# A change to a kernel

A Trainium2 kernel in Tile. Each change is traced through the code before it is run; then its result is given, and at the end why.

## The inputs

From the reference program:

~~~python
D_MODEL = 1024
BATCH = 1
SEQ = 1024
DEPTH = 2
CHUNK = 64
POOL_WINDOWS = (2, 4, 8, 16)
POOL_GROUPS = len(POOL_WINDOWS)
D_POOL = D_MODEL // 2
POOL_GW = D_POOL // POOL_GROUPS
D_CONV = D_MODEL // 2
CONV_WIDTH = 31
D_IN_EVEN = D_POOL + 2 * D_CONV
D_MIX_EVEN = D_POOL + D_CONV
SGU_LEN = 2 * CHUNK
SGU_HEADS = 4
D_SGU = D_MODEL
SGU_HD = D_SGU // SGU_HEADS
D_FF = 2816
FFN_CONV_WIDTH = 3
N_EVEN = (DEPTH + 1) // 2
N_ODD = DEPTH // 2
EPS = 1e-6
kernel_name = "pool_conformer_sgu_convffn_hybrid"
_first_inputs = setup_inputs
~~~

The reference program's inputs, by name, type and shape:

~~~text
x: float32 [1, 1024, 1024]
ev_w_in: float32 [1, 1024, 1536]
ev_pool_w: float32 [1, 4, 128, 128]
ev_pool_scale: float32 [1, 512]
ev_conv_w: float32 [1, 31, 512]
ev_conv_b: float32 [1, 512]
ev_cn_g: float32 [1, 512]
ev_cn_b: float32 [1, 512]
ev_w_out: float32 [1, 1024, 1024]
od_w_in: float32 [1, 1024, 2048]
od_vn_g: float32 [1, 1024]
od_vn_b: float32 [1, 1024]
od_w_s: float32 [1, 4, 128, 128]
od_b_s: float32 [1, 4, 128]
od_w_out: float32 [1, 1024, 1024]
ffn_w_up: float32 [2, 1024, 5632]
ffn_conv_w: float32 [2, 3, 5632]
ffn_conv_b: float32 [2, 5632]
ffn_w_down: float32 [2, 2816, 1024]
mix_norm_g: float32 [2, 1024]
ffn_norm_g: float32 [2, 1024]
final_norm_g: float32 [1024]
~~~

## The kernel

This version passes the check below. Parts that the changes do not touch are left out, as marked.

~~~python
# ... lines 1 to 4 stand in the diff
from concourse import mybir
from concourse._compat import with_exitstack
# ... lines 7 to 12 stand in the diff
P = 128
D = 1024
S = 1024
HS = S // 2
KT = D // P
DP = 512
WINDOWS = (2, 4, 8, 16)
CW = 31
DFF = 2816
NF = DFF // P
NB = 2
# ... lines 24 to 30 left out
NORM_LAG = ((8, 10), (6, 3), (7, 2), (0, 0))
# ... lines 32 to 34 left out
for _name, _w in (
    ("mix_g", 2 * KT),
    ("ffn_g", 2 * KT),
    ("fin_g", KT),
# ... lines 39 to 45 left out
    ("fconv_w", 2 * 3 * 2 * NF),
    ("fconv_b", 2 * 2 * NF),
):
    COLS[_name] = _n
    _n += _w
NCOLS = _n
@with_exitstack
def trunk_kernel(ctx: ExitStack, tc: tile.TileContext, a: dict, out: bass.AP):
    nc = tc.nc
# ... lines 55 to 68 stand in the diff
        return HS if h < 2 else HS // 2
    def half(h):
        lo = h * HS if h < 2 else HS + (h - 2) * HS // 2
        return slice(lo, lo + width(h))
    pend = []
    def later(n, fn):
        pend.append([n, fn])
    def tick(n=1):
        for p in pend:
            p[0] -= n
        while True:
            due = [p for p in pend if p[0] <= 0]
            if not due:
# ... lines 82 to 87 stand in the diff
    nc.vector.memset(ones, 1.0)
    mean_c = const.tile([P, 1], F32, name="mean_c")
    nc.vector.memset(mean_c, 1.0 / DP)
    mhalf = const.tile([P, 4], F32, name="mhalf")
    nc.vector.memset(mhalf, -0.5)
    inv_cnt = const.tile([P, 16], F32, name="inv_cnt")
    for t in range(16):
        nc.gpsimd.memset(inv_cnt[:, t : t + 1], 1.0 / (t + 1))
    table = const.tile([P, 1], F32, name="table")
    nc.scalar.activation(table, ones, AF.Sigmoid)
    g0 = const.tile([P, KT], F32, name="g0")
    nc.scalar.dma_start(g0, cols_d[:, COLS["mix_g"] : COLS["mix_g"] + KT])
    cols = const.tile([P, NCOLS], F32, name="cols")
    def col(name, i):
        c = COLS[name] + i
        return cols[:, c : c + 1]
    def split(src, H, L, leng=None):
# ... lines 105 to 115 stand in the diff
        return load_split(w_d, [P, KT, P], name, leng=leng)
    def mm3(outs, wH, wL, xs, first, last):
        for o, (xH, xL) in zip(outs, xs):
            nc.tensor.matmul(o, wH, xH, start=first, stop=False)
            nc.tensor.matmul(o, wH, xL, start=False, stop=False)
        for o, (xH, xL) in zip(outs, xs):
            nc.tensor.matmul(o, wL, xH, start=False, stop=last)
        tick(sum(o.shape[-1] for o in outs) / HS)
    def gemm_half(o, W, act, h, ks=range(KT)):
        for k in ks:
            mm3([o], W[0][:, k], W[1][:, k], [act[k][h]], k == 0, k == KT - 1)
    def gemm(W, act, name):
        pt = ps2(f"p_{name}")
        for k in range(KT):
            mm3(pt, W[0][:, k], W[1][:, k], act[k], k == 0, k == KT - 1)
        return pt
    def gemm_pair(Ws, act, name):
        pts = [[None, None] for _ in range(2)]
        for h in range(2):
            for i in range(2):
                pts[i][h] = ps(f"p_{name}{i}_{h}")
                gemm_half(pts[i][h], Ws[i], act, h)
        return pts
# ... lines 139 to 167 left out
    class Norm:
        def __init__(self, gname, goff, name, pool=npool, tags=("acc", "sq")):
            self.g, self.off, self.name, self.pool, self.tags = gname, goff, name, pool, tags
            self.acc = [{} for _ in range(4)]
        def feed(self, k, h, eng=nc.vector):
            n = f"{self.name}{k}{h}"
            acc = self.acc[h]
            sq = self.pool.tile([P, width(h)], F32, tag=self.tags[eng in acc], name=f"sq_{n}", bufs=2)
            nc.scalar.activation(sq, x[k][:, half(h)], AF.Square)
            if eng in acc:
                eng.tensor_tensor(acc[eng], acc[eng], sq, op=ALU.add)
            else:
                acc[eng] = sq
        def apply(self, h, fn, d0, d1):
            n = f"{self.name}{h}"
            def stats():
                st = ps(f"st_{n}")
                token_sums(st, list(self.acc[h].values()))
                r = rstd(st, width(h) // P, 1.0 / D, n)
                later(d1, lambda: fn(h, bcast(r, n)))
            later(d0, stats)
        def to(self, act):
            def fn(h, rb):
                for k in range(KT):
                    hf = npool.tile([P, HS], F32, tag="hf", name=f"hf_{self.name}{k}{h}", bufs=3)
                    nc.vector.scalar_tensor_tensor(
                        hf, x[k][:, half(h)], col(self.g, self.off + k), rb, op0=ALU.mult, op1=ALU.mult
                    )
                    H, L = act_half(act, k, h)
                    split(hf, H, L, nc.vector if k % 2 == 0 else nc.gpsimd)
            return fn
# ... lines 199 to 207 stand in the diff
                o = ps(f"po_{name}{h}{m}")
                for i, k in enumerate(order):
# ... lines 210 to 329 stand in the diff
            nc.gpsimd.memset(gl[c][:, :PAD], 0.0)
        y = [[None, None] for _ in range(4)]
        def conv(c, h, acc):
            def src(k):
                o = PAD + h * HS - (CW - 1 - k)
                return gl[c][:, o : o + HS]
            def w(k):
                return col("conv_w", c * CW + k)
            n = f"{c}{h}"
            nc.scalar.activation(acc, src(CW - 1), AF.Identity, bias=col("conv_b", c), scale=w(CW - 1))
            side = None
            for k in range(NSIDE[c]):
                pr = mp.tile([P, HS], F32, tag="pr" if k else "side", name=f"pr{n}_{k}", bufs=2)
                nc.scalar.activation(pr, src(k), AF.Copy, scale=w(k))
                if side is None:
                    side = pr
                else:
                    nc.gpsimd.tensor_tensor(side, side, pr, op=ALU.add)
            for k in range(CW - 2, NSIDE[c] - 1, -1):
                yield nc.vector.scalar_tensor_tensor(acc, src(k), w(k), acc, op0=ALU.mult, op1=ALU.add)
            if h == 0:
                y[c][0] = mp.tile([P, HS], F32, tag="y", name=f"y{c}0", bufs=4)
            else:
                y[c][1] = gl[c][:, PAD + HS :]
            nc.vector.tensor_tensor(y[c][h], acc, side, op=ALU.add)
        def convs(a_, b_, lead=0):
            runs = [conv(*i, ps("pc%d%d" % i)) for i in (a_, b_)]
            for step in range(lead):
                ins = next(runs[0])
            with tc.issue_after(ins.ins) if lead else nullcontext():
                while runs:
                    runs = [r for r in runs if next(r, None) is not None]
        n0 = [Norm("mix_g", 0, "n0"), Norm("mix_g", 0, "n0", mp, ("side", "pr"))]
        h0 = new_act(KT)
        rb = [mp.tile([P, HS], F32, tag="y", name=f"rb{h}", bufs=4) for h in range(2)]
        warm = ps("warm")
        for i in range(WARM):
            nc.tensor.matmul(warm[:, :P], ident, ident, start=True, stop=True)
# ... lines 368 to 375 stand in the diff
                ks = slice(lo, lo + step)
                nc.sync.dma_start(raw[:, ks], src[:, ks])
                last_split = split(raw[:, ks], W[0][:, ks], W[1][:, ks], nc.vector)
                if not h:
                    for k in range(lo, lo + step):
                        nc.sync.dma_start(x[k][:, half(0)], xT[k * P : (k + 1) * P, half(0)])
            if h:
                for k in range(KT):
                    nc.sync.dma_start(x[k][:, half(1)], xT[k * P : (k + 1) * P, half(1)])
        nc.scalar.dma_start(cols, cols_d)
        nc.sync.dma_start(pw, a["pool_w"].rearrange("g c d -> c g d"))
        for h in range(2):
            for k in range(KT):
                xk, g = x[k][:, half(h)], g0[:, k : k + 1]
                H, L = act_half(h0, k, h)
                made = nc.scalar.activation(H, xk, AF.Copy, scale=g)
                nc.vector.scalar_tensor_tensor(L, xk, g, H.bitcast(F32), op0=ALU.mult, op1=ALU.subtract)
        p0 = []
        def have_rb(h, p):
            nc.scalar.copy(rb[h], p)
            if h == 1:
                glu(0, *p0)
        for h in range(2):
            with tc.issue_after((made if h else last_split).ins):
                for k in range(KT):
                    n0[h].feed(k, h, nc.gpsimd if k % 2 and not h else nc.vector)
            n0[h].apply(h, have_rb, N0LAG[h], 3)
        def w_in(f):
            return wtile(a["ev_in"][f], f"win{f}")
        def glu(c, pv, pg):
            for h in range(2):
                g = gl[c][:, PAD + h * HS : PAD + (h + 1) * HS]
                nc.vector.tensor_tensor(g, pg[h], rb[h], op=ALU.mult)
                nc.scalar.activation(g, g, AF.Sigmoid)
                (nc.gpsimd if c else nc.vector).tensor_tensor(g, g, rb[h], op=ALU.mult)
                nc.vector.tensor_tensor(g, pv[h], g, op=ALU.mult)
        def val_gate(c):
            pv, pg = [gemm(w_in(f), h0, f"vg{f}") for f in (4 + c, 8 + c)]
            glu(c, pv, pg)
        ya = [None] * 4
        def pool_group(g, delay):
# ... lines 417 to 423 stand in the diff
                    nc.gpsimd.memset(u[:, :16], 0.0)
                else:
                    nc.vector.tensor_tensor(u[:, :16], pz[0][:, HS - 16 :], rb[0][:, HS - 16 :], op=ALU.mult)
                nc.vector.tensor_tensor(u[:, 16:], pz[h], rb[h], op=ALU.mult)
                s, width = u, 1
                while width < w:
                    t = npool.tile([P, n], F32, tag="acc", name=f"s{g}{h}_{width}")
                    lo = 16 - w + 2 * width
                    nc.gpsimd.tensor_tensor(t[:, lo:], s[:, lo:], s[:, lo - width : n - width], op=ALU.add)
                    s, width = t, 2 * width
                lo = 16
                if h == 0:
                    nc.gpsimd.tensor_tensor(s[:, 16 : 16 + w], s[:, 16 : 16 + w], inv_cnt[:, :w], op=ALU.mult)
                    lo += w
                nc.scalar.activation(s[:, lo:], s[:, lo:], AF.Copy, scale=1.0 / w)
                nc.gpsimd.tensor_tensor(pa[:, half(h)], s[:, 16:], u[:, 16:], op=ALU.subtract)
            def mix():
# ... lines 441 to 447 stand in the diff
                    nc.scalar.activation(H, p, AF.Copy, scale=sc)
                    nc.vector.scalar_tensor_tensor(L, p, sc, H.bitcast(F32), op0=ALU.mult, op1=ALU.subtract)
            later(delay, mix)
        yb = new_act(4)
        def ln(h, d):
            acc = None
            def center():
                nonlocal acc
                mb = ps(f"mb{h}")
                for c in range(4):
                    nc.tensor.matmul(mb, mean_c.broadcast_to([P, P]), y[c][h], start=c == 0, stop=c == 3)
                for c in range(4):
                    nc.vector.tensor_tensor(y[c][h], y[c][h], mb, op=ALU.subtract)
                    if c == 0:
                        acc = npool.tile([P, HS], F32, tag="acc", name=f"lacc{h}")
                        nc.scalar.activation(acc, y[c][h], AF.Square)
                    else:
                        sq = npool.tile([P, HS], F32, tag="sq", name=f"lsq{c}{h}", bufs=2)
                        nc.scalar.activation(sq, y[c][h], AF.Square)
                        nc.vector.tensor_tensor(acc, acc, sq, op=ALU.add)
                later(d[1], var)
            def var():
                st = ps(f"st_ln{h}")
                token_sums(st, [acc])
                r = rstd(st, 4, 1.0 / DP, f"ln{h}")
                later(d[2], lambda: swish(r))
            def swish(r):
                rb = bcast(r, f"ln{h}")
                for c in range(4):
                    yt = y[c][h]
                    b = col("cn_b", c)
                    nc.vector.scalar_tensor_tensor(yt, yt, col("cn_g", c), rb, op0=ALU.mult, op1=ALU.mult)
                    sg = npool.tile([P, HS], F32, tag="hf", name=f"ysg{c}{h}", bufs=3)
                    nc.scalar.activation(sg, yt, AF.Sigmoid, bias=b)
                    nc.vector.scalar_tensor_tensor(yt, yt, b, sg, op0=ALU.add, op1=ALU.mult)
                    H, L = act_half(yb, c, h)
# ... lines 484 to 490 stand in the diff
        def out_ya():
            for m in range(KT):
                if m % 2 == 0:
                    W = wout(m, slice(0, 4), f"evoa{m}")
                pt = ps2(f"poa{m}")
                for k in (3, 2, 1, 0):
                    mm3(pt, W[0][:, m % 2, k], W[1][:, m % 2, k], ya[k], k == 3, k == 0)
                for h in range(2):
                    nc.vector.tensor_tensor(x[m][:, half(h)], pt[h], x[m][:, half(h)], op=ALU.add)
        def out_yb(h):
            for m in range(KT):
                if m % 2 == 0:
                    W = wout(m, slice(4, 8), f"evob{m}{h}")
                o = ps(f"pob{m}{h}")
                for k in range(4):
# ... lines 506 to 512 stand in the diff
        pool_group(3, 40)
        val_gate(2)
        convs((1, 0), (1, 1))
        pool_group(2, 40)
        convs((2, 0), (2, 1))
        pool_group(1, 40)
        pool_group(0, 31)
        val_gate(3)
        convs((3, 0), (3, 1), LEAD)
        tick(1000)
        ln(0, LN0)
        out_ya()
        ln(1, LN1)
        out_yb(0)
# ... lines 527 to 539 stand in the diff
                out=ws, in_=ws, pattern=[[0, 4], [1, P]], compare_op=ALU.is_ge, fill=0.0, base=0,
                channel_multiplier=-1,
            )
            pt = ps("rows")
            nc.tensor.matmul(
                pt, ones.broadcast_to([P, P]), ws.rearrange("p a b -> p (a b)"), start=True, stop=True
            )
            for j in range(KT):
                q = slice(j // 2 * P, (j // 2 + 1) * P)
                nc.vector.scalar_tensor_tensor(
                    bias[:, j], pt[:, q], col("vn_b", j), bs[:, j // 2], op0=ALU.mult, op1=ALU.add
# ... lines 551 to 557 stand in the diff
        Ws = [wtile(a["od_u"][j], f"odu{j}") for j in range(2)]
        for j, pt in enumerate(gemm_pair(Ws, h2, "odu")):
            evict_u(j, pt)
        later(8, spatial_weights)
        for j in range(2, KT):
            evict_u(j, gemm(wtile(a["od_u"][j], f"odu{j}"), h2, f"odu{j}"))
        v = [[None, None] for _ in range(2)]
        def gate_in(h):
            for ch in range(2):
                pts = [ps(f"pv{h}{ch}_{i}") for i in range(4)]
                for k2 in range(4):
                    src = a["od_in"][k2 * 2 * P : (k2 + 1) * 2 * P, D + ch * HS : D + (ch + 1) * HS]
                    H, L = load_split(src.rearrange("(k p) c -> p k c", p=P), [P, 2, HS], f"wv{h}{ch}{k2}")
                    for kk in range(2):
                        k = 2 * k2 + kk
                        aH, aL = h2[k][h]
                        for n in range(4):
                            o = pts[n]
                            tn = slice(n * P, (n + 1) * P)
                            nc.tensor.matmul(o, aH[:, tn], H[:, kk], start=k == 0, stop=False)
# ... lines 578 to 600 left out
        uv = new_act(KT)
        def spatial(h, j):
            pt = ps(f"psv{h}{j}")
            for n in range(4):
                vs = v[h][j // 4][:, n, (j % 4) * P : (j % 4 + 1) * P]
                nc.tensor.matmul(pt[:, n * P : (n + 1) * P], vs, ws[:, j // 2], start=True, stop=True)
            sv = pt.rearrange("p (n q) -> p n q", q=P)
            nc.vector.scalar_tensor_tensor(
                sv, sv, col("vn_g", j), bias[:, j : j + 1].broadcast_to([P, 4, P]), op0=ALU.mult, op1=ALU.add
            )
            ut = u[j][:, half(h)]
            nc.vector.tensor_tensor(ut, pt, ut, op=ALU.mult)
            H, L = act_half(uv, j, h)
            split(ut, H, L, nc.vector if j % 2 == 0 else nc.gpsimd)
        gate_in(0)
        for j in range(KT):
            later(28 + 4 * j, lambda j=j: spatial(0, j))
        gate_in(1)
        tick(1000)
# ... lines 620 to 638 stand in the diff
    k, f = w.shape
    return np.ascontiguousarray(w.reshape(k // P, P, f // P, P).transpose(2, 1, 0, 3))
def _columns(v):
    return np.ascontiguousarray(v).reshape(-1, P).T
def kernel(**inputs):
    import concourse.bacc as bacc
    from concourse.bass_utils import run_bass_kernel_spmd
    i = {k: np.asarray(v) for k, v in inputs.items()}
    conv_w = i["ev_conv_w"][0].reshape(CW, 4, P).transpose(1, 0, 2)
# ... lines 648 to 661 left out
    arrays = {
        "xT": np.ascontiguousarray(i["x"][0].T),
        "cols": np.ascontiguousarray(np.concatenate([_columns(c) for c in cols], axis=1)),
        "ev_in": _tiles(i["ev_w_in"][0]),
        "pool_w": i["ev_pool_w"][0],
        "ev_out": _tiles(i["ev_w_out"][0]),
        "od_in": i["od_w_in"][0],
        "od_u": _tiles(i["od_w_in"][0][:, :D]),
        "wsT": np.ascontiguousarray(i["od_w_s"][0].transpose(2, 0, 1)),
# ... lines 671 to 680 stand in the diff
    }
    out = nc.dram_tensor("outT", (D, S), F32, kind="ExternalOutput").ap()
    with tile.TileContext(nc, schedule_with_timeline_sim=True) as tc:
        with tc.manual_schedule(engines={mybir.EngineType.PE}):
            trunk_kernel(tc, aps, out)
    r = run_bass_kernel_spmd(nc, [{f"in_{k}": v for k, v in arrays.items()}], core_ids=[0])
    return np.ascontiguousarray(r.results[0]["outT"].T)[None]
~~~

## The check

Each version is built for the chip and then run in the instruction-level simulator with its race detector on. The run must end, and the outputs must be finite and agree with the reference within bounds. A version can fail by a data race, a semaphore race, a deadlock, NaN or inf, wrong values, a read of memory that it has not written, or a refusal by the build. The simulator fills memory that was never written with NaN and refuses most reads of bytes that still belong to an earlier tile. Tile gives a tile its slot at its first write; tiles of one tag take their slots in the order in which the code first writes them, while other ready work may be reordered; a deadlock over slots is found when the kernel is built.

## Change 1, to the kernel above

~~~diff
--- before.py
+++ after.py
@@ -1,4 +1,4 @@
-from contextlib import ExitStack, nullcontext
+from contextlib import ExitStack, contextmanager, nullcontext
 import numpy as np
 import concourse.bass as bass
 import concourse.tile as tile
@@ -7,6 +7,7 @@
 from concourse.masks import make_identity
 F32 = mybir.dt.float32
 F32R = mybir.dt.float32r
+BF16 = mybir.dt.bfloat16
 AF = mybir.ActivationFunctionType
 ALU = mybir.AluOpType
 PSUM = bass.MemoryType.PSUM
@@ -55,14 +56,20 @@
     xT, cols_d = a["xT"], a["cols"]
     const = ctx.enter_context(tc.tile_pool(name="const", bufs=1))
     xpool = ctx.enter_context(tc.tile_pool(name="xpool", bufs=1))
-    hpool = ctx.enter_context(tc.tile_pool(name="hpool", bufs=4 * KT))
-    wr = ctx.enter_context(tc.tile_pool(name="wr", bufs=2))
-    wh = ctx.enter_context(tc.tile_pool(name="wh", bufs=4))
+    actp = ctx.enter_context(tc.tile_pool(name="actp", bufs=28))
     npool = ctx.enter_context(tc.tile_pool(name="npool", bufs=2))
     tiny = ctx.enter_context(tc.tile_pool(name="tiny", bufs=2))
-    psum = ctx.enter_context(tc.tile_pool(name="psum", bufs=8, space=PSUM))
+    now = {}
+    @contextmanager
+    def stage(name, psum):
+        with (
+            tc.tile_pool(name=name, bufs=1, reuse_waits="tile") as mp,
+            tc.tile_pool(name=f"ps_{name}", bufs=psum, space=PSUM, reuse_waits="tile") as pp,
+        ):
+            now.update(mp=mp, pp=pp)
+            yield mp
     def ps(name):
-        return psum.tile([P, HS], F32, tag="pp", name=name)
+        return now["pp"].tile([P, HS], F32, tag="pp", name=name)
     def ps2(name):
         return [ps(f"{name}_{h}") for h in range(2)]
     def width(h):
@@ -82,6 +89,8 @@
                 return
             pend.remove(due[0])
             due[0][1]()
+    zero = const.tile([P, HS], BF16, name="zero")
+    nc.vector.memset(zero, 0.0)
     ident = const.tile([P, P], F32, name="ident")
     make_identity(nc, ident)
     ones = const.tile([P, 1], F32, name="ones")
@@ -105,11 +114,12 @@
         made = nc.scalar.copy(H, src)
         (leng or nc.gpsimd).tensor_tensor(L, src, H.bitcast(F32), op=ALU.subtract)
         return made
-    def load_split(src_ap, shape, name, rawpool=wr, hlpool=wh, rtag="wr", htag="wh", nr=2, nh=4, leng=None):
-        raw = rawpool.tile(shape, F32, tag=rtag, name=f"r_{name}", bufs=nr)
+    def load_split(src_ap, shape, name, leng=None):
+        mp = now["mp"]
+        raw = mp.tile(shape, F32, tag="wr", name=f"r_{name}", bufs=2)
         nc.sync.dma_start(raw, src_ap)
-        H = hlpool.tile(shape, F32R, tag=htag, name=f"H_{name}", bufs=nh)
-        L = hlpool.tile(shape, F32R, tag=htag, name=f"L_{name}", bufs=nh)
+        H = mp.tile(shape, F32R, tag="wh", name=f"H_{name}", bufs=4)
+        L = mp.tile(shape, F32R, tag="wh", name=f"L_{name}", bufs=4)
         split(raw, H, L, leng)
         return H, L
     def wtile(w_d, name, leng=None):
@@ -199,9 +209,10 @@
     def new_act(n):
         return [[None, None] for _ in range(n)]
     def act_half(act, k, h):
-        act[k][h] = [hpool.tile([P, HS], F32R, tag="h", name=f"act{i}{k}{h}") for i in "HL"]
+        t = actp.tile([P, 2, HS], F32R, tag="act", name=f"act{k}{h}")
+        act[k][h] = [t[:, i] for i in range(2)]
         return act[k][h]
-    def out_proj(w_d, act, nxt, nact, name, order=range(KT)):
+    def out_proj(w_d, act, nxt, fin, name, order=range(KT)):
         for h in range(2):
             for m in range(KT):
                 W = wtile(w_d[m], f"{name}{m}_{h}")
@@ -210,120 +221,291 @@
                     mm3([o], W[0][:, k], W[1][:, k], [act[k][h]], i == 0, i == KT - 1)
                 nc.vector.tensor_tensor(x[m][:, half(h)], o, x[m][:, half(h)], op=ALU.add)
                 nxt.feed(m, h)
-            nxt.apply(h, nxt.to(nact), *NORM_LAG[h])
-    evicted = []
-    def ffn(layer, act, hid_pool, nxt, fin, parts):
-        with tc.tile_pool(name=f"ffn{layer}", bufs=1) as fp:
-            def wup(j):
-                return [wtile(a["w_up"][layer, part * NF + j], f"u{layer}_{part}_{j}") for part in range(2)]
-            def up(j):
-                z = []
-                if j == 0:
-                    pts = gemm_pair(wup(j), act, f"u{layer}_{j}")
+            nxt.apply(h, fin, *NORM_LAG[h])
+    def new_set():
+        return actp.tile([P, 2, HS], F32R, tag="act", name="set")
+    def put_set(sets, p, src, leng):
+        t = new_set()
+        nc.scalar.copy(t[:, 0], src)
+        leng.tensor_tensor(t[:, 1], src, t[:, 0].bitcast(F32), op=ALU.subtract)
+        sets[p].append((t[:, 0], t[:, 1]))
+    BUFS = {"raw": 3, "S": 2, "hl": 6, "z": 4}
+    def buf(tag, shape, dtype, name):
+        if tag == "m":
+            return npool.tile(shape, dtype, tag="hf", name=name, bufs=3)
+        return now["mp"].tile(shape, dtype, tag=tag, name=name, bufs=BUFS[tag])
+    class Quad:
+        def __init__(self, name, load, nk, sets, evict):
+            self.name, self.nk, self.sets, self.evict = name, nk, sets, evict
+            self.load, self.a, self.sums = load, None, {}
+        def operand(self, p):
+            if self.a is None:
+                self.a = self.load()
+            a11, a12, a21, a22 = self.a
+            n = self.name
+            w = [P, self.nk, P]
+            if p in (5, 6) and 1 not in self.sums:
+                s = buf("S", [P, 2, self.nk * P], F32, f"S12_{n}")
+                s1, s2 = [s[:, i].rearrange("p (k c) -> p k c", c=P) for i in range(2)]
+                nc.gpsimd.tensor_tensor(s1, a21, a22, op=ALU.add)
+                nc.gpsimd.tensor_tensor(s2, s1, a11, op=ALU.subtract)
+                self.sums[1], self.sums[2] = s1, s2
+            if p in (7, 3) and 3 not in self.sums:
+                s = buf("S", [P, 2, self.nk * P], F32, f"S34_{n}")
+                s3, s4 = [s[:, i].rearrange("p (k c) -> p k c", c=P) for i in range(2)]
+                nc.gpsimd.tensor_tensor(s3, a11, a21, op=ALU.subtract)
+                nc.gpsimd.tensor_tensor(s4, a12, self.sums[2], op=ALU.subtract)
+                self.sums[3], self.sums[4] = s3, s4
+            src = {1: a11, 2: a12, 4: a22}[p] if p in (1, 2, 4) else self.sums[{5: 1, 6: 2, 7: 3, 3: 4}[p]]
+            t = buf("hl", [P, 2, self.nk * P], F32R, f"w{p}_{n}")
+            H, L = [t[:, i].rearrange("p (k c) -> p k c", c=P) for i in range(2)]
+            nc.scalar.copy(H, src)
+            nc.gpsimd.tensor_tensor(L, src, H.bitcast(F32), op=ALU.subtract)
+            return H, L
+        def product(self, p, o, start):
+            H, L = self.operand(p)
+            B = self.sets[p]
+            for k in range(self.nk):
+                xH, xL = B[k]
+                first = start and k == 0
+                nc.tensor.matmul(o, H[:, k], xH, start=first, stop=False, skip_group_check=True)
+                nc.tensor.matmul(o, H[:, k], xL, start=False, stop=False, skip_group_check=True)
+                nc.tensor.matmul(o, L[:, k], xH, start=False, stop=k == self.nk - 1, skip_group_check=True)
+                tick()
+        def step(self, p):
+            n = self.name
+            if p == 1:
+                self.qa = now["pq"].tile([P, HS], F32, tag="qa", name=f"qa_{n}")
+                self.product(1, self.qa, True)
+                self.qb = now["pq"].tile([P, HS], F32, tag="qb", name=f"qb_{n}")
+                if now["primed"] < 2:
+                    now["primed"] += 1
+                    nc.tensor.matmul(self.qb, zero[:, :P], zero, start=True, stop=True)
+                nc.scalar.copy(self.qb, self.qa)
+            elif p == 5:
+                self.qe = now["pq"].tile([P, HS], F32, tag="qe", name=f"qe_{n}")
+                self.product(5, self.qe, True)
+                self.s5 = buf("m", [P, HS], F32, f"s5_{n}")
+                nc.scalar.copy(self.s5, self.qe)
+                self.evict(5, self)
+            elif p == 6:
+                self.product(6, self.qb, False)
+                nc.vector.tensor_tensor(self.qe, self.qb, self.s5, op=ALU.add)
+            elif p == 2:
+                self.product(2, self.qa, False)
+                self.evict(11, self)
+            elif p == 7:
+                self.product(7, self.qb, False)
+                self.evict(22, self)
+            elif p == 3:
+                self.product(3, self.qe, False)
+                self.evict(12, self)
+            else:
+                self.product(4, self.qb, False)
+                self.evict(21, self)
+    def run_quads(quads, half_first):
+        n = len(quads)
+        order, i0 = [(0, 1), (0, 5)], 0
+        if half_first:
+            order = [(0, 1), (0, 2), (1, 1), (1, 2), (0, 5), (1, 5), (0, 6), (1, 6), (0, 7), (1, 7)]
+            order += [(0, 3), (1, 3), (0, 4), (2, 1), (1, 4), (2, 5)]
+            i0 = 2
+        for i in range(i0, n):
+            order += [(i, 6), (i, 2), (i + 1, 1), (i, 7), (i, 3), (i + 1, 5), (i, 4)]
+        for i, p in order:
+            if i < n:
+                yield i, p
+                quads[i].step(p)
+    def first_sets(nxt, sets):
+        def fn(h, rb):
+            def norm(k, o):
+                nc.vector.scalar_tensor_tensor(
+                    o, x[k][:, half(h)], col(nxt.g, nxt.off + k), rb, op0=ALU.mult, op1=ALU.mult
+                )
+            n = f"{nxt.name}"
+            if h == 0:
+                for p, lo in ((1, 0), (2, 4)):
+                    for k in range(lo, lo + 4):
+                        hf = npool.tile([P, HS], F32, tag="hf", name=f"hf_{n}{k}", bufs=3)
+                        norm(k, hf)
+                        put_set(sets, p, hf, nc.vector if k % 2 == 0 else nc.gpsimd)
+                return
+            for k in range(4):
+                b, t, t34 = [buf("z", [P, 2, HS], F32, f"{i}_{n}{k}") for i in ("b", "t", "t34")]
+                norm(k, b[:, 0])
+                H, L = [i.bitcast(F32) for i in sets[1][k]]
+                nc.vector.tensor_tensor(t[:, 0], b[:, 0], H, op=ALU.subtract)
+                nc.vector.tensor_tensor(t[:, 0], t[:, 0], L, op=ALU.subtract)
+                put_set(sets, 5, t[:, 0], nc.gpsimd)
+                norm(k + 4, b[:, 1])
+                nc.vector.tensor_tensor(t[:, 1], b[:, 1], t[:, 0], op=ALU.subtract)
+                put_set(sets, 6, t[:, 1], nc.vector)
+                nc.vector.tensor_tensor(t34[:, 0], b[:, 1], b[:, 0], op=ALU.subtract)
+                put_set(sets, 7, t34[:, 0], nc.vector if k % 2 else nc.gpsimd)
+                put_set(sets, 3, b[:, 1], nc.gpsimd)
+                H, L = [i.bitcast(F32) for i in sets[2][k]]
+                nc.vector.tensor_tensor(t34[:, 1], H, t[:, 1], op=ALU.subtract)
+                nc.vector.tensor_tensor(t34[:, 1], t34[:, 1], L, op=ALU.add)
+                put_set(sets, 4, t34[:, 1], nc.vector)
+        return fn
+    def new_sets():
+        return {p: [] for p in range(1, 8)}
+    NP = NF // 2
+    def turns(cap=3, window=4, build=9.0, mm=4.8):
+        done, made, free, t, last, todo = [0] * 4, [], [0.0] * NP, 0.0, 0.0, []
+        while min(done) < NP:
+            m = len([x for x in todo if x[0] == "turn"]) % 4
+            while len(made) < NP and len(made) < min(done) + window:
+                i = len(made)
+                last = max(last, free[i - window] if i >= window else 0.0) + build
+                made.append(last)
+                todo.append(("build", i))
+            lo = done[m]
+            hi = min(max(sum(a <= t for a in made), lo + 1), lo + cap, len(made))
+            t = max(t, made[hi - 1]) + mm * (hi - lo)
+            todo.append(("turn", m, lo, hi))
+            done[m] = hi
+            for i in range(min(done)):
+                free[i] = free[i] or t
+        return todo
+    def up(layer, sets, hid_d):
+        def load(j):
+            def fn():
+                raws = []
                 for part in range(2):
-                    f = part * NF + j
-                    n = f"u{layer}_{part}_{j}"
-                    if j == 0:
-                        pt = pts[part]
-                    else:
-                        pt = gemm(wtile(a["w_up"][layer, f], n), act, n)
-                    w = [col("fconv_w", (layer * 3 + i) * 2 * NF + f) for i in range(3)]
-                    b = col("fconv_b", layer * 2 * NF + f)
-                    zt = fp.tile([P, S], F32, tag="z", name=f"z_{n}", bufs=3)
+                    r = buf("raw", [P, KT, P], F32, f"r_u{layer}_{part}_{j}")
+                    nc.sync.dma_start(r, a["w_up"][layer, part * NF + j])
+                    raws.append(r)
+                return raws[0][:, :4], raws[0][:, 4:], raws[1][:, :4], raws[1][:, 4:]
+            return fn
+        def evict(j):
+            z, edge = [None, None], [None]
+            def taps(part):
+                f = part * NF + j
+                w = [col("fconv_w", (layer * 3 + i) * 2 * NF + f) for i in range(3)]
+                return w, col("fconv_b", layer * 2 * NF + f)
+            def main(part, h, src):
+                w, b = taps(part)
+                if z[part] is None:
+                    z[part] = buf("z", [P, 2, HS], F32, f"z{part}_{layer}_{j}")
+                o = z[part][:, h]
+                nc.scalar.activation(o, src, AF.Identity, bias=b, scale=w[2])
+                for s in (1, 2):
+                    nc.vector.scalar_tensor_tensor(
+                        o[:, s:], src[:, : HS - s], w[2 - s], o[:, s:], op0=ALU.mult, op1=ALU.add
+                    )
+            def border(part, last):
+                w, _ = taps(part)
+                o = z[part][:, 1]
+                for s in (1, 2):
+                    nc.vector.scalar_tensor_tensor(
+                        o[:, :s], last[:, 2 - s :], w[2 - s], o[:, :s], op0=ALU.mult, op1=ALU.add
+                    )
+            def fn(c, q):
+                if c == 11:
+                    main(0, 0, q.qa)
+                    edge[0] = tiny.tile([P, 2], F32, tag="edge", name=f"edge{layer}_{j}", bufs=3)
+                    nc.scalar.copy(edge[0], q.qa[:, HS - 2 :])
+                elif c == 22:
+                    nc.vector.tensor_tensor(q.s5, q.qb, q.s5, op=ALU.add)
+                    main(1, 1, q.s5)
+                elif c == 12:
+                    main(0, 1, q.qe)
+                    border(0, edge[0])
+                elif c == 21:
+                    main(1, 0, q.qb)
+                    border(1, q.qb[:, HS - 2 :])
                     for h in range(2):
-                        nc.scalar.activation(zt[:, half(h)], pt[h], AF.Identity, bias=b, scale=w[2])
-                    for s in (1, 2):
-                        for h, lo, hi in ((0, 0, HS - s), (0, HS - s, HS), (1, 0, HS - s)):
-                            o = zt[:, h * HS + lo + s : h * HS + hi + s]
-                            nc.vector.scalar_tensor_tensor(
-                                o, pt[h][:, lo:hi], w[2 - s], o, op0=ALU.mult, op1=ALU.add
-                            )
-                    z.append(zt)
-                H = hid_pool.tile([P, S], F32R, tag="hid", name=f"dH{layer}_{j}")
-                L = hid_pool.tile([P, S], F32R, tag="hid", name=f"dL{layer}_{j}")
-                for h in range(2):
-                    cs = half(h)
-                    sg = fp.tile([P, HS], F32, tag="sg", name=f"sg{layer}_{j}{h}")
-                    nc.scalar.activation(sg, z[1][:, cs], AF.Sigmoid)
-                    nc.vector.tensor_tensor(z[1][:, cs], z[1][:, cs], sg, op=ALU.mult)
-                    nc.vector.tensor_tensor(z[0][:, cs], z[0][:, cs], z[1][:, cs], op=ALU.mult)
-                    split(z[0][:, cs], H[:, cs], L[:, cs], nc.vector)
-                return H, L
-            def wdown(b, mg, n, other=False):
-                src = a["w_down"][layer, b * NB * P : (b + 1) * NB * P, mg * HS : (mg + 1) * HS]
-                return load_split(
-                    src.rearrange("(f p) c -> p f c", p=P), [P, NB, HS], n, fp, *((wh, "wrd", "wh") if other else (fp, "wrd", "whd"))
+                        sg = buf("m", [P, HS], F32, f"sg{layer}_{j}{h}")
+                        nc.scalar.activation(sg, z[1][:, h], AF.Sigmoid)
+                        nc.vector.tensor_tensor(z[1][:, h], z[1][:, h], sg, op=ALU.mult)
+                        nc.vector.tensor_tensor(z[0][:, h], z[0][:, h], z[1][:, h], op=ALU.mult)
+                    nc.sync.dma_start(hid_d[j], z[0])
+            return fn
+        quads = [Quad(f"u{layer}_{j}", load(j), 4, sets, evict(j)) for j in range(NF)]
+        for _ in run_quads(quads, True):
+            pass
+    def down(layer, hid_d, nxt):
+        made = {}
+        def build(i):
+            z = []
+            for f in (2 * i, 2 * i + 1):
+                t = buf("z", [P, 2, HS], F32, f"d{layer}_{f}")
+                nc.sync.dma_start(t, hid_d[f])
+                z.append(t)
+            b11, b12, b21, b22 = z[0][:, 0], z[0][:, 1], z[1][:, 0], z[1][:, 1]
+            t12 = buf("z", [P, 2, HS], F32, f"t12d{layer}_{i}")
+            s = new_sets()
+            put_set(s, 1, b11, nc.vector)
+            nc.vector.tensor_tensor(t12[:, 0], b12, b11, op=ALU.subtract)
+            put_set(s, 5, t12[:, 0], nc.vector)
+            nc.vector.tensor_tensor(t12[:, 1], b22, t12[:, 0], op=ALU.subtract)
+            put_set(s, 6, t12[:, 1], nc.vector)
+            put_set(s, 2, b21, nc.vector)
+            nc.vector.tensor_tensor(b12, b22, b12, op=ALU.subtract)
+            put_set(s, 7, b12, nc.vector)
+            put_set(s, 3, b22, nc.vector)
+            nc.vector.tensor_tensor(b21, b21, t12[:, 1], op=ALU.subtract)
+            put_set(s, 4, b21, nc.vector)
+            made[i] = s
+        def load(m, lo, hi):
+            def fn():
+                raws = []
+                for mm in (2 * m, 2 * m + 1):
+                    r = buf("raw", [P, 2 * (hi - lo), P], F32, f"r_d{layer}_{mm}_{lo}")
+                    nc.sync.dma_start(r, a["w_down"][layer, mm, :, 2 * lo : 2 * hi])
+                    raws.append(r.rearrange("p (k two) c -> p two k c", two=2))
+                return raws[0][:, 0], raws[0][:, 1], raws[1][:, 0], raws[1][:, 1]
+            return fn
+        def evict(m, final):
+            def add(mm, h, src, eng=nc.vector):
+                xs = x[mm][:, half(h)]
+                eng.tensor_tensor(xs, src, xs, op=ALU.add)
+            def fn(c, q):
+                if c == 5:
+                    add(2 * m + 1, 1, q.s5, nc.gpsimd)
+                    return
+                mm, h, src = {
+                    11: (2 * m, 0, q.qa), 22: (2 * m + 1, 1, q.qb), 12: (2 * m, 1, q.qe), 21: (2 * m + 1, 0, q.qb)
+                }[c]
+                add(mm, h, src)
+                if final:
+                    nxt.feed(mm, h)
+            return fn
+        todo = turns()
+        quads = []
+        when = {}
+        for what in todo:
+            if what[0] == "build":
+                when.setdefault(len(quads), []).append(what[1])
+            else:
+                _, m, lo, hi = what
+                class Sets:
+                    def __init__(self, lo, hi):
+                        self.lo, self.hi = lo, hi
+                    def __getitem__(self, p):
+                        return [made[i][p][0] for i in range(self.lo, self.hi)]
+                quads.append(
+                    Quad(f"d{layer}_{m}_{lo}", load(m, lo, hi), hi - lo, Sets(lo, hi), evict(m, hi == NP))
                 )
-            def down(b, hid):
-                for mg in range(2):
-                    H, L = wdown(b, mg, f"wd{layer}_{b}_{mg}")
-                    for mi in range(4):
-                        m = mg * 4 + mi
-                        pt = ps2(f"pd{layer}_{b}_{m}")
-                        for f in range(NB):
-                            aH, aL = hid[b * NB + f]
-                            mm3(
-                                pt,
-                                H[:, f, mi * P : (mi + 1) * P],
-                                L[:, f, mi * P : (mi + 1) * P],
-                                [(aH[:, half(t)], aL[:, half(t)]) for t in range(2)],
-                                f == 0,
-                                f == NB - 1,
-                            )
-                        for t in range(2):
-                            nc.vector.tensor_tensor(x[m][:, half(t)], pt[t], x[m][:, half(t)], op=ALU.add)
-            def down_last(bs, hid, parts):
-                fs = [b * NB + f for b in bs for f in range(NB)]
-                kept = {}
-                for h in parts:
-                    for mg in range(2):
-                        if h == 3:
-                            ws = kept[mg]
-                        else:
-                            ws = kept[mg] = [
-                                wdown(b, mg, f"wd{layer}_{b}_{mg}_{h}", (h, mg) == (2, 1)) for b in bs
-                            ]
-                        pts = [ps(f"pdl{layer}_{mg}{i}{h}")[:, : width(h)] for i in range(4)]
-                        def prod(mi, f):
-                            i = fs.index(f)
-                            H, L = ws[i // NB]
-                            aH, aL = hid[f]
-                            cs = slice(mi * P, (mi + 1) * P)
-                            mm3(
-                                [pts[mi]], H[:, i % NB, cs], L[:, i % NB, cs],
-                                [(aH[:, half(h)], aL[:, half(h)])], i == 0, i == len(fs) - 1,
-                            )
-                        def evict(mi):
-                            m = mg * 4 + mi
-                            evicted.append(
-                                nc.vector.tensor_tensor(
-                                    x[m][:, half(h)], pts[mi], x[m][:, half(h)], op=ALU.add
-                                )
-                            )
-                            nxt.feed(m, h)
-                        late = 1 if (h, mg) == (0, 0) else NB
-                        for f in fs[: NB]:
-                            for mi in range(4):
-                                prod(mi, f)
-                        for f in fs[NB : -late]:
-                            for mi in range(4):
-                                prod(mi, f)
-                        for mi in range(4):
-                            for f in fs[-late:]:
-                                prod(mi, f)
-                            evict(mi)
-                    nxt.apply(h, fin, *NORM_LAG[h + (len(parts) > 2 and h == 0)])
-            hid, done = [], 0
-            nb = NF // NB
-            for j in range(NF):
-                hid.append(up(j))
-                if j >= NB and (j - NB) % NB == 0 and done < nb - 2:
-                    down(done, hid)
-                    done += 1
-            down_last((nb - 2, nb - 1), hid, parts)
-    poolA = tc.tile_pool(name="poolA1", bufs=8)
-    hidp = poolA.__enter__()
-    with tc.tile_pool(name="mix0", bufs=1) as mp:
+        for i, p in run_quads(quads, False):
+            if p == 1:
+                for b in when.get(i, ()):
+                    build(b)
+    def ffn(layer, sets, nxt, fin):
+        hid_d = [tc.dram_tile([P, 2, HS], F32, name=f"hid{layer}_{j}") for j in range(NF)]
+        with (
+            stage(f"ffn{layer}", 2) as fp,
+            tc.tile_pool(name=f"pq{layer}", bufs=2, space=PSUM, reuse_waits="tile") as pq,
+        ):
+            now.update(pq=pq, primed=0)
+            tick(1000)
+            up(layer, sets, hid_d)
+            down(layer, hid_d, nxt)
+            for h in range(2):
+                nxt.apply(h, fin, 0, 0)
+            tick(1000)
+    with stage("mix0", 8) as mp:
         pw = mp.tile([P, 4, P], F32, name="pw")
         gl = [mp.tile([P, PAD + S], F32, name=f"gl{c}") for c in range(4)]
         for c in range(4):
@@ -368,8 +550,8 @@
         first = []
         for h in range(2):
             src = a["ev_in"][4 + 4 * h]
-            raw = wr.tile([P, KT, P], F32, tag="wr", name=f"r_first{h}")
-            W = [wh.tile([P, KT, P], F32R, tag="wh", name=f"{i}_first{h}") for i in "HL"]
+            raw = mp.tile([P, KT, P], F32, tag="wr", name=f"r_first{h}", bufs=2)
+            W = [mp.tile([P, KT, P], F32R, tag="wh", name=f"{i}_first{h}", bufs=4) for i in "HL"]
             first.append(W)
             step = 4 if h else 2
             for lo in range(0, KT, step):
@@ -417,7 +599,7 @@
             w = WINDOWS[g]
             n = HS + 16
             pz = gemm(w_in(g), h0, f"za{g}")
-            pa = hidp.tile([P, S], F32, tag="hid", name=f"pa{g}")
+            pa = actp.tile([P, S], F32, tag="act", name=f"pa{g}")
             for h in range(2):
                 u = npool.tile([P, n], F32, tag="hf", name=f"u{g}{h}", bufs=3)
                 if h == 0:
@@ -441,7 +623,7 @@
                 pt = ps2(f"ppool{g}")
                 for h in range(2):
                     nc.tensor.matmul(pt[h], pw[:, g], pa[:, half(h)], start=True, stop=True)
-                H, L = [hidp.tile([P, S], F32R, tag="hid", name=f"ya{i}{g}") for i in "HL"]
+                H, L = [actp.tile([P, S], F32R, tag="act", name=f"ya{i}{g}") for i in "HL"]
                 sc = col("pool_scale", g)
                 ya[g] = [(H[:, half(h)], L[:, half(h)]) for h in range(2)]
                 for p, (H, L) in zip(pt, ya[g]):
@@ -484,7 +666,8 @@
                     split(yt, H, L, nc.vector if c % 2 == 0 else nc.gpsimd)
             later(d[0], center)
         n1 = Norm("ffn_g", 0, "n1")
-        h1 = new_act(KT)
+        h1 = new_sets()
+        to_h1 = first_sets(n1, h1)
         def wout(m, ks, name):
             src = a["ev_out"][m : m + 2, :, ks].rearrange("m p k c -> p m k c")
             return load_split(src, [P, 2, 4, P], name)
@@ -506,7 +689,7 @@
                     mm3([o], W[0][:, m % 2, k], W[1][:, m % 2, k], [yb[k][h]], k == 0, k == 3)
                 nc.vector.tensor_tensor(x[m][:, half(h)], o, x[m][:, half(h)], op=ALU.add)
                 n1.feed(m, h)
-            n1.apply(h, n1.to(h1), *NORM_LAG[h])
+            n1.apply(h, to_h1, *NORM_LAG[h])
         p0 += gemm_pair(first, h0, "vg0")
         val_gate(1)
         convs((0, 0), (0, 1))
@@ -527,13 +710,12 @@
         out_yb(1)
     n2 = Norm("mix_g", KT, "n2")
     h2 = new_act(KT)
-    ffn(0, h1, hidp, n2, n2.to(h2), (0, 1))
-    poolA.__exit__(None, None, None)
-    with tc.tile_pool(name="mix1", bufs=1) as mp:
+    ffn(0, h1, n2, n2.to(h2))
+    with stage("mix1", 8) as mp:
         bias = mp.tile([P, KT, P], F32, name="bias")
         ws = mp.tile([P, 4, P], F32, name="ws")
         def spatial_weights():
-            bs = wr.tile([P, 4, P], F32, tag="wr", name="bs")
+            bs = mp.tile([P, 4, P], F32, tag="wr", name="bs", bufs=2)
             nc.sync.dma_start(ws, a["wsT"])
             nc.sync.dma_start(bs, a["b_s"].partition_broadcast(P))
             nc.gpsimd.affine_select(
@@ -551,7 +733,7 @@
                 )
         u = []
         def evict_u(j, pt):
-            ut = mp.tile([P, S], F32, tag="u", name=f"ut{j}", bufs=KT)
+            ut = actp.tile([P, S], F32, tag="act", name=f"ut{j}")
             for h in range(2):
                 nc.scalar.activation(ut[:, half(h)], pt[h], AF.Gelu)
             u.append(ut)
@@ -620,19 +802,17 @@
         for j in range(KT):
             later(28 + 4 * j, lambda j=j: spatial(1, j))
         n3 = Norm("ffn_g", KT, "n3")
-        h3 = new_act(KT)
-        out_proj(a["od_out"], uv, n3, h3, "odo")
+        h3 = new_sets()
+        out_proj(a["od_out"], uv, n3, first_sets(n3, h3), "odo")
     n4 = Norm("fin_g", 0, "n4")
     def final(h, rb):
         def store(k):
             xk = x[k][:, half(h)]
-            with tc.issue_after(evicted[-1].ins):
-                nc.vector.scalar_tensor_tensor(xk, xk, col("fin_g", k), rb, op0=ALU.mult, op1=ALU.mult)
+            nc.vector.scalar_tensor_tensor(xk, xk, col("fin_g", k), rb, op0=ALU.mult, op1=ALU.mult)
             nc.sync.dma_start(out[k * P : (k + 1) * P, half(h)], xk)
         for k in range(KT):
-            later(0 if h == 3 else k, lambda k=k: store(k))
-    with tc.tile_pool(name="poolA3", bufs=8) as hidp:
-        ffn(1, h3, hidp, n4, final, (0, 2, 3))
+            later(0, lambda k=k: store(k))
+    ffn(1, h3, n4, final)
     while pend:
         tick(1)
 def _tiles(w):
@@ -671,10 +851,10 @@
         "b_s": i["od_b_s"][0],
         "od_out": _tiles(i["od_w_out"][0]),
         "w_up": np.stack([_tiles(w) for w in i["ffn_w_up"]]),
-        "w_down": i["ffn_w_down"],
+        "w_down": np.stack([_tiles(w) for w in i["ffn_w_down"]]),
     }
     arrays = {k: np.ascontiguousarray(v) for k, v in arrays.items()}
-    nc = bacc.Bacc("TRN2", target_bir_lowering=False, num_devices=1)
+    nc = bacc.Bacc("TRN2", target_bir_lowering=False, num_devices=1, dynamic_dma_scratch_size=1024)
     aps = {
         k: nc.dram_tensor(f"in_{k}", v.shape, mybir.dt.from_np(v.dtype), kind="ExternalInput").ap()
         for k, v in arrays.items()
~~~

### Trace

1. Hunks in order.
- Imports: `contextmanager`, `BF16`.
- Pools: `hpool`, `wr`, `wh`, `psum` give way to `actp` (tag `act`, 28 slots of 4096 B) and per-stage pools in `now`.
- New constant `zero`, memset on VectorE.
- `load_split`: tags `wr` (2) and `wh` (4) move to the stage pool.
- `act_half`: H and L share one `[P, 2, HS]` tile.
- `out_proj` takes `fin`. `ffn` is rebuilt on seven products per quad: tags `raw` 3, `S` 2, `hl` 6, `z` 4, `hf` 3; PSUM `qa`, `qb`, `qe`; DRAM `hid_d`.
- mix0: `first` tiles, `pa`, `ya` change pools; `h1` becomes sets.
- mix1: `bs`, `ut` change pools; `h3` becomes sets.
- `final` loses `issue_after(evicted[-1].ins)`, an ordering hint; reads and writes of `xk` stay tracked.
- Host: `w_down` tiled; DMA scratch 1024 B.

2. Algebra. s1 = a21+a22, s2 = s1−a11, s3 = a11−a21, s4 = a12−s2. Sets: 5 = b12−b11, 6 = b22−set5, 7 = b22−b12, 3 = b22, 4 = b21−set6. `qa` = P1+P2 = C11. `qb` = P1+P6, `qe` = that + P5 + P3 = C12. `qb`+P7+`s5` = C22. Set 4 carries the minus sign, so `qb`+P4 = C21. The identities hold in `first_sets` and in `build`.

3. Written-bits. Does a `start=False` matmul overwrite the value that `nc.scalar.copy(self.qb, self.qa)` placed? The Trainium skill, PSUM — Partial Sum Buffer, says engine writes leave the bits alone, and a matmul without the first flag adds only where the bit is set. `matmul(self.qb, zero[:, :P], zero, start=True, stop=True)` sets all 512 columns for the first two `qb` tiles. Both are live together in the `half_first` order, so they hold both slots. No later `start=True` targets `qb`. `qe` gets its bits from `product(5, self.qe, True)`. The seeds are added to.

4. PSUM space and operands. `pq` is 3 tags × 2 = 6 banks, plus 2 in `ps_ffn`: 8. `tensor_tensor(self.qe, self.qb, self.s5)` has one PSUM input. The GpSimd add in `down` reads `q.s5`, an SBUF tile. All legal.

5. When the second-half sets are made. `apply(1, to_h1, 6, 3)` is pending at the end of mix0. `tick(1000)` in `ffn` runs `stats`, which appends a fresh count of 3, not yet due. It fires at the third `tick()` of product (0,1). `now["mp"]` is then the ffn pool, and sets 5, 6, 7, 3, 4 are filled before (0,5) reads them. `act` holds 8 + 20 = 28 of 28, with `yb` already released.

6. SBUF bytes in the ffn stage, limit about 228,200 with the DMA scratch at 1024 B. `actp` 114688; `x` 8 × 4096 = 32768; stage 12288 + 8192 + 24576 + 16384 = 61440; `npool` `acc` 2 × 2112, `sq` 2 × 2048, `hf` 3 × 2112 = 14656. Sum 223552, leaving about 4,600. `zero` 1024, `ident` 512, small constants about 224, `edge` 96; the printed part of `cols` is 392 columns, 1568 B. The rest of `cols` and the tiles of `rstd` are left out, so the total cannot be completed. The printed lines show no overflow; the margin is thin.

7. Tag `raw` in `up`, order (0,1), (0,2), (1,1), (1,2), (0,5), (1,5), (0,6), (1,6), (0,7). `load(0)` writes `r_u0_0_0` and `r_u0_1_0`; `load(1)` writes `r_u0_0_1` and `r_u0_1_1`. That is four tiles on 3 slots. Which of the first three can be released for the fourth?
- `r_u0_0_0` is read by `tensor_tensor(s3, a11, a21)` and `tensor_tensor(s4, a12, self.sums[2])` of quad 0, both writing `S34_u0_0`.
- `r_u0_1_0` is read by the same `s3` line through `a21`.
- `r_u0_0_1` is read by `tensor_tensor(s2, s1, a11)` of quad 1, which needs `s1` from the fourth tile.
The fourth tile therefore waits on the first write of `S34_u0_0`.

8. Tag `S`, 2 slots. The code first writes `S12_u0_0` at (0,5), `S12_u0_1` at (1,5), `S34_u0_0` at (0,7), `S34_u0_1` at (1,7). Tiles of one tag are first written in that order, so `S34_u0_0` follows `S12_u0_1`. The first write of `S12_u0_1` is `tensor_tensor(s1, a21, a22)` on `r_u0_1_1`. The chain: `r_u0_1_1` needs a `raw` slot, that slot needs `s3` of quad 0, `s3` must follow `s1` of quad 1, and `s1` needs `r_u0_1_1`. It is a cycle, and reordering of other work does not touch it.

9. Would `S` alone suffice if `raw` had room? `S12_u0_0` stays live until `s4` of quad 0 reads `sums[2]`, and that line writes into `S34_u0_0`. `S12_u0_1` stays live until `s4` of quad 1, in `S34_u0_1`. With both slots so held, `S34_u0_0` never gets one: a second cycle at the same place.

10. Steady order from quad 2. `S12_i` is released after `s4` at (i,7), before `S12_{i+1}` at (i+1,5); two slots serve. The second raw tile of quad i+1 takes the slot freed by `s3` and `s4` of quad i. `z` peaks at 4 in the opening and lower afterwards. `hf` holds one `s5` and two `sg`. Only the opening pair is at fault.

11. `down`. `turns()` by hand: builds 0–3, then quads 0–3 cover pairs 0–1, 0–1, 0–2, 0–3 (upper end exclusive). Build 4 comes before quad 4 (pairs 1–4), build 5 before quad 6 (2–5), build 10 before quad 12 (7–10), and the last quad covers 10–11. From build 4 on, no quad reads the build placed just ahead of it. `build` fills sets in the order 1, 5, 6, 2, 7, 3, 4, close to the order in which the previous quad frees the oldest pair, so 28 slots serve. `hid_d[f]` is written at evict 21 of quad f, before `down` reads it.

12. `act` in the mixers. mix0 peaks at `h0` 16 + `pa` 4 + `ya` 8 = 28 at most. mix1 holds `h2` 16 + `ut` 8, then `uv` takes slots freed after `gate_in(0)`. `Norm.feed` in `down` keeps one `acc` per half on 2 slots. All within count.

13. Weighing. The arithmetic, the written-bits and the schedule of `down` close. The space sum is near the limit but rests on lines left out, so a refusal for space is only possible. The slot cycle of steps 7–9 between `raw` and `S` in the first two quads of layer 0 follows from printed lines on every schedule. The forecast is a deadlock over slots, found when the kernel is built.

Verdict before the run: it deadlocks (chance of passing: 3 in 100).

### Result

The version deadlocked.

~~~text
DeadlockException: Deadlock detected!
Tile r_u0_1_1_2475 (needed by I-2476, InstDMACopy from kernel.py::377) is waiting for a slot of tag 'raw' of pool 'ffn0' (bufs=3); all of that tag's slots are held by r_u0_0_0_2320, r_u0_0_1_2473, r_u0_1_0_2322.
If the tiles on a line above must be live at the same time, raise bufs= for their tag or give some of them another tag.
  line 863, in kernel: with tile.TileContext(nc, schedule_with_timeline_sim=True) as tc:
~~~

## Trying a fix

Steps 7 and 8 found it: `r_u0_1_1_2475` waits while `r_u0_0_0_2320`, `r_u0_0_1_2473` and `r_u0_1_0_2322` hold all 3 `raw` slots. Step 9's `S` cycle lies behind it. With 3 `raw` and 2 `S` slots and the sums as built here, quad 0's `s3` and `s4` must precede (1,5); reordering the opening cures both without more SBUF.

~~~diff
--- before.py
+++ after.py
@@ -308,6 +308,6 @@
         order, i0 = [(0, 1), (0, 5)], 0
         if half_first:
-            order = [(0, 1), (0, 2), (1, 1), (1, 2), (0, 5), (1, 5), (0, 6), (1, 6), (0, 7), (1, 7)]
-            order += [(0, 3), (1, 3), (0, 4), (2, 1), (1, 4), (2, 5)]
+            order = [(0, 1), (0, 2), (1, 1), (1, 2), (0, 5), (0, 6), (0, 7), (0, 3), (1, 5), (0, 4)]
+            order += [(1, 6), (2, 1), (1, 7), (1, 3), (2, 5), (1, 4)]
             i0 = 2
         for i in range(i0, n):
~~~

`s4` of quad 0 now releases `r_u0_0_0` and `S12_u0_0` before `s1` of quad 1 needs `r_u0_1_1` and `S12_u0_1`. Both first `qb` tiles stay live together, so both banks are primed, and each quad keeps 5, 6, 7, 3, 4 in order. No buffer count or byte changes. The risks are a hidden slot deadlock in `down`, the thin space margin and a race not yet reached; passing is somewhat more likely than not. Chance of passing: 66 in 100.

The patched version passed the check.

The patch cures the fault: the same slot counts now build and run clean, in the check only, since the patched version was not run on a chip. It gives up pairing quads 0 and 1 beyond products 1 and 2; `half_first` still runs those four before set 5. The forecast's doubts about space, `down` and a race did not come true. "must precede (1,5)" holds for 3 `raw` and 2 `S` slots.

## Why change 1 failed

The deciding rule is the check's own: a tile gets its slot at its first write, and tiles of one tag are first written in code order. Before the change each raw weight tile was read by its own `split` alone, so `gemm_pair` could open two on two slots and neither release waited on a later weight tile.

On a chip. The build stops while the instructions are being ordered, so no program exists and nothing reaches a chip.

The trace in hindsight. Steps 7 and 8 decided it and hold. The second cycle, step 9's on `S`, is not reported by the message; in the patched version the order puts `S34_u0_0` ahead of `S12_u0_1`, which removes it too, though no run tested it alone.

Step 6 rested on left-out lines for `x` and `cols`, and step 12 partly on left-out lines of `gate_in`. The patched version has every slot count and size unchanged and builds, which settles the space doubt. Its pass supports steps 2, 3 and 11 in the simulator only.

To carry over. When a change interleaves two units of work, count the tiles of each tag that they open together, and follow each holder's readers through the first-write order of the other tags to see whether it depends on the tile still waiting for a slot.
